# A change to a kernel

A Trainium2 kernel in Tile. Each change is traced through the code before it is run; then its result is given, and at the end why.

## The inputs

From the reference program:

~~~python
D_MODEL = 1024
BATCH = 1
SEQ = 256
DEPTH = 2
N_MEM = 256
EPS = 1e-6
A_WIDTH = D_MODEL // 2
A_CONV = 3
B_HEADS = 8
B_HEAD_DIM = D_MODEL // (2 * B_HEADS)
DILATED_PATTERN = ((128, 1), (512, 4), (2048, 16))
C_HEADS = 8
C_HEAD_DIM = D_MODEL // C_HEADS
C_CONV = 4
C_CHUNK = 64
X_HEADS = 4
X_HEAD_DIM = 64
D_FF = 2816
N_EXPERTS = 8
TOP_K = 2
D_FF_EXPERT = D_FF // 2
N_EVEN = (DEPTH + 1) // 2
N_ODD = DEPTH // 2
N_META = 16
BLOCK = 128
D_INNER = 2 * D_MODEL
SSD_HEAD_DIM = 64
SSD_HEADS = D_INNER // SSD_HEAD_DIM
SSD_GROUPS = 8
SSD_HEADS_PER_GROUP = SSD_HEADS // SSD_GROUPS
SSD_STATE = 128
CONV_WIDTH = 4
CONV_DIM = D_INNER + 2 * SSD_GROUPS * SSD_STATE
ATTN_HEAD_DIM = 64
ATTN_Q_HEADS = D_MODEL // ATTN_HEAD_DIM
ATTN_KV_HEADS = ATTN_Q_HEADS // 4
ATTN_REP = ATTN_Q_HEADS // ATTN_KV_HEADS
D_ATTN = ATTN_Q_HEADS * ATTN_HEAD_DIM
D_KV = ATTN_KV_HEADS * ATTN_HEAD_DIM
WINDOW = 128
ROPE_THETA = 10000.0
N_BRANCH = 2
D_FF_2 = 4 * D_MODEL
def setup_inputs(seed=0):
    out = dict(first_inputs(seed))
    for name, value in second_inputs(seed + 1).items():
        if name != "x":
            out[name + "_2"] = value
    return out
def setup_inputs(seed=0):
    import zlib
    import numpy as np
    out = dict(_drawn_inputs(seed))
    spreads = {}
    factors = {'norm_xattn': 8.0,
     'ev_k_norm': 2.894,
     'xa_q_norm': 2.935,
     'norm1_g_2': 3.955,
     'b_gate_2': 8.0,
     'conv_b_2': 8.0,
     'd_skip_2': 64.0,
     'ssd_norm_g_2': 5.996,
     'q_norm_g_2': 8.0,
     'k_norm_g_2': 8.0,
     'sinks_2': 26.243,
     'norm2_g_2': 2.953}
    for name, (base, spread) in spreads.items():
        noise = np.random.default_rng([zlib.crc32(name.encode()), seed]).standard_normal(out[name].shape)
        drawn = base * np.exp(spread * noise) if base else spread * noise
        out[name] = jnp.asarray(drawn.astype(out[name].dtype))
    for name, factor in factors.items():
        out[name] = (out[name] * factor).astype(out[name].dtype)
    return out
~~~

## The kernel

This version passes the check below. Parts that the changes do not touch are left out, as marked.

~~~python
import numpy as np
import concourse.bass as bass
from concourse import mybir
F32 = mybir.dt.float32
F32R = mybir.dt.float32r
AF = mybir.ActivationFunctionType
ALU = mybir.AluOpType
AX = mybir.AxisListType
P = 128
D = 1024
T1 = 256
META = 16
T2 = 272
EPS = 1e-6
BIG = 1e30
WCOLS = 2048
COMMON = {
    "acc": (T2, 1), "sq": (T2, 2), "hn": (T2, 2), "rb": (T2, 1), "hsq": (T2, 2), "cv": (T2, 2), "sth": (T2, 2),
    "W": (512, 2), "rsv": (72, 3), "rtok": (4, 2), "hst": (24, 4), "den": (16, 2), "am": (16, 6), "gain2": (1, 4),
    "xt": (2 * T2, 24),
}
RINGS_A = {
    "xe": (2 * T2, 4), "tA": (T2, 3), "tB": (T2, 3), "tC": (T2, 3), "yv": (T2, 2), "L": (T2, 12), "KV": (2 * T2, 5), "xk": (2 * T2, 2),
    "oa": (P, 2),
}
RINGS_B = {
    "yv": (T2, 2), "L": (T1, 16), "lv": (7 * P, 1), "B": (512, 12), "vp": (T1, 4), "on": (T1, 4), "vn": (T1, 4),
    "S": (P, 4), "kd": (P, 4), "oa": (P, 4), "jk": (P, 1),
# ... lines 29 to 35 stand in the diff
    "xe": (2 * T2, 8), "tA": (T2, 2), "tB": (T2, 2), "tC": (256, 1), "yv": (256, 2), "L": (T2, 15), "KV": (2 * T2, 3),
    "mask": (432, 1), "vb": (256, 1), "E": (1024, 2), "q0": (P, 2), "dt": (96, 6), "ac": (384, 1),
# ... lines 38 to 43 stand in the diff
BV = [(0, 72), (72, 72), (144, 128)]
def _tiles(w, cols, c):
# ... lines 46 to 65 left out
class Pack:
    def __init__(self):
        self.parts, self.off, self.n = [], {}, 0
    def add(self, name, a):
# ... lines 70 to 72 left out
        self.parts.append(a)
# ... lines 74 to 94 left out
    p.add("before", np.tile((e[None, :] < e[:, None]).reshape(1, 64), (P, 1)))
# ... lines 96 to 104 left out
    p.rope = np.concatenate([cos.T[i % 32], sin.T[i % 32] * sign[:, None].astype(np.float32)], axis=1)
# ... lines 106 to 108 left out
    add = np.where(ok, 0.0, -BIG).astype(np.float32)
# ... lines 110 to 194 left out
class Net:
    def __init__(self, tc, A, soff, coff, ctx, first):
        self.tc, self.nc, self.A = tc, tc.nc, A
# ... lines 198 to 207 left out
        self.uid, self.loads, self.rings = 0, 0, {}
# ... lines 209 to 214 left out
        self.first = self.load(first, 8)
# ... lines 216 to 221 left out
    def use(self, rings, pool):
        for tag, (words, bufs) in rings.items():
            self.rings[tag] = (pool, words, bufs)
# ... lines 225 to 230 left out
    def wt(self, shape, tag):
        pool, words, bufs = self.rings[tag]
        self.uid += 1
        t = pool.tile([P, words], F32, name=f"{tag}_{self.uid}", tag=tag, bufs=bufs)
        n = int(np.prod(shape[1:]))
        v = t[:shape[0], :n]
        if len(shape) == 3:
            v = v.rearrange("p (a b) -> p a b", b=shape[2])
        elif len(shape) == 4:
            v = v.rearrange("p (a b c) -> p a b c", b=shape[2], c=shape[3])
        return v
    def xt(self, tag="xt"):
        pool, words, bufs = self.rings[tag]
        self.uid += 1
        return pool.tile([P, 2, T2], F32R, name=f"{tag}_{self.uid}", tag=tag, bufs=bufs)
# ... lines 246 to 251 left out
    def load(self, ap, kt):
# ... lines 253 to 255 left out
        out = []
        step = kt if n <= WCOLS // 2 else (kt + 1) // 2
# ... lines 258 to 264 stand in the diff
            self.nc.sync.dma_start(raw, ap[:, k0 * c:k0 * c + m])
            out.append((m // c, c, raw))
        return out
    def weights(self, ap, kt):
        nc = self.nc
        out = []
        for t, c, raw in ap if isinstance(ap, list) else self.load(ap, kt):
            self.uid += 1
            hi = self.whi.tile([P, WCOLS // 2], F32R, name=f"whi_{self.uid}", tag="whi")
            lo = self.wlo.tile([P, WCOLS // 2], F32R, name=f"wlo_{self.uid}", tag="wlo")
# ... lines 275 to 278 left out
    def mm3(self, out, wh, wl, x, t0, t1, start, stop):
        mm = self.nc.tensor.matmul
# ... lines 281 to 287 stand in the diff
            wk = self.weights(ap, kt)
            cols = [(s, min(P, wk[0][0].shape[1] - s)) for s in range(0, wk[0][0].shape[1], P)]
            for group in [cols] if fresh else [[c] for c in cols]:
                ps = [self.mm()[:w, :t1 - t0] for s, w in group]
                for k, (wh, wl) in enumerate(wk):
                    for p, (s, w) in zip(ps, group):
                        self.mm3(p, wh[:, s:s + w], wl[:, s:s + w], X[k], t0, t1, k == 0, k == kt - 1)
# ... lines 295 to 300 stand in the diff
        kt = len(X)
        for j, ap in enumerate(aps):
            wk = self.weights(ap, kt)
            c = wk[0][0].shape[1]
            for b, (o, n) in enumerate(blocks):
# ... lines 306 to 311 left out
                evac(j, b, ps)
    def split(self, dst, src, scale=None):
        nc = self.nc
        if scale is None:
            nc.scalar.activation(dst[:, 0], src, AF.Copy)
            nc.vector.tensor_tensor(out=dst[:, 1], in0=src, in1=dst[:, 0], op=ALU.subtract)
        else:
            nc.scalar.activation(dst[:, 0], src, AF.Copy, scale=scale)
            nc.vector.scalar_tensor_tensor(out=dst[:, 1], in0=src, scalar=scale, in1=dst[:, 0],
                                           op0=ALU.mult, op1=ALU.subtract)
    def rsqrt(self, out, in_, scale, n, eps=EPS):
        nc = self.nc
        V = nc.vector
        t = self.wt([P, 3, n], "rsv")
        v, a, y = (t[:, i, :] for i in range(3))
        V.tensor_scalar(out=v, in0=in_, scalar1=scale, scalar2=eps, op0=ALU.mult, op1=ALU.add)
# ... lines 328 to 331 left out
        V.tensor_scalar(out=y.bitcast(I32), in0=v.bitcast(I32), scalar1=1, scalar2=None, op0=ALU.logical_shift_right)
        V.tensor_scalar(out=y.bitcast(I32), in0=y.bitcast(I32), scalar1=-1.0, scalar2=float(0x5f3759df),
# ... lines 334 to 338 left out
    def rms(self, src, gain, T, blocks, pre, both=None, rb=None):
        nc = self.nc
        X = [self.xt() for _ in range(8)]
        if pre is None:
            ss = [self.sm()[:, :1] for _ in blocks]
# ... lines 344 to 388 left out
    def head_stats(self, sqs, blocks, scale, row=None):
        nc = self.nc
        nh, nb = 2 * len(sqs), len(blocks)
        ps = self.sm()
# ... lines 393 to 401 left out
        V = nc.vector
        p3 = ps[:, :nb * nh].rearrange("p (b h) -> p b h", b=nb)
        bc = row[:, :nb].unsqueeze(2).to_broadcast((P, nb, nh))
        V.tensor_tensor(out=r3, in0=p3, in1=bc, op=ALU.mult)
        V.tensor_tensor(out=r3, in0=r3, in1=bc, op=ALU.mult)
        self.rsqrt(r, r, scale, nb * nh)
        V.tensor_tensor(out=r3, in0=r3, in1=bc, op=ALU.mult)
# ... lines 409 to 411 left out
        ps = self.sm()
# ... lines 413 to 431 left out
    def hv(self, t0=META):
        return [self.h[:, k, t0:] for k in range(8)]
    def residual(self, t0=META):
        def evac(m, ps):
# ... lines 436 to 440 left out
    def even_mixer(self):
        nc, A = self.nc, self.A
        X, rb, r = self.rms(self.hv(), self.S("norm_mix0"), T1, B1, pre=False)
# ... lines 444 to 454 left out
        self.first = None
# ... lines 456 to 461 left out
        cnt, add = (self.wt([P, 2, 256], "KV") for _ in range(2))
# ... lines 463 to 467 left out
        V = [self.wt([P, 512], "KV") for _ in range(2)]
# ... lines 469 to 471 left out
        Y = [self.xt() for _ in range(8)]
# ... lines 473 to 510 left out
        st = {}
# ... lines 512 to 532 left out
    def cross_kv(self, l):
        nc, A = self.nc, self.A
# ... lines 535 to 539 left out
        X, _, _ = self.rms(mem, self.S(f"norm_mem{l}"), T1, B1, pre=True)
# ... lines 541 to 561 left out
    def cross(self, l, kv):
        nc, A = self.nc, self.A
        k, v = kv
        X, _, r = self.rms(self.hv(), self.S(f"norm_xattn{l}"), T1, B1, pre=None)
        q = [self.xt() for _ in range(2)]
        sqs = []
        def qev(m, ps):
# ... lines 569 to 575 left out
        Y = [self.xt() for _ in range(2)]
        for b in range(2):
            for j in range(2):
                o = self.wt([P, P], "oa")
                first = None
                for u in range(2):
# ... lines 582 to 595 left out
                    first = tp if first is None else first
# ... lines 597 to 609 left out
    def swiglu(self):
        nc, A = self.nc, self.A
        X, rb, _ = self.rms(self.hv(), self.S("norm_ffn0"), T1, B1, pre=False)
        st = {}
# ... lines 614 to 635 left out
        V = nc.vector
        t = self.wt([P, 4, n], "W")
        a, s, s2, p = (t[:, i, :] for i in range(4))
        V.scalar_tensor_tensor(out=a, in0=x, scalar=-1.0, in1=x, op0=ALU.mult, op1=ALU.max)
        nc.scalar.activation(s, a, AF.Exp, scale=-1.0)
        V.tensor_scalar(out=a, in0=s, scalar1=2.0, scalar2=None, op0=ALU.add)
        V.reciprocal(a, a)
        V.tensor_tensor(out=s, in0=s, in1=a, op=ALU.mult)
        V.tensor_tensor(out=s2, in0=s, in1=s, op=ALU.mult)
        V.tensor_scalar(out=p, in0=s2, scalar1=1.0 / 17, scalar2=None, op0=ALU.mult)
        for c in (15, 13, 11, 9, 7, 5, 3):
            V.scalar_tensor_tensor(out=p, in0=p, scalar=1.0 / c, in1=s2, op0=ALU.add, op1=ALU.mult)
        V.scalar_tensor_tensor(out=p, in0=p, scalar=1.0, in1=s, op0=ALU.add, op1=ALU.mult)
        V.tensor_scalar(out=a, in0=x, scalar1=0.0, scalar2=None, op0=ALU.max)
        V.scalar_tensor_tensor(out=out, in0=p, scalar=2.0, in1=a, op0=ALU.mult, op1=ALU.add)
    def conv(self, ps, w, n, bias=None):
# ... lines 652 to 664 left out
        nc.scalar.activation(th, x, AF.Tanh, scale=0.5)
        nc.vector.scalar_tensor_tensor(out=out, in0=th, scalar=1.0, in1=x, op0=ALU.add, op1=ALU.mult)
    def delta_mixer(self):
        nc, A = self.nc, self.A
        V, G, mm = nc.vector, nc.gpsimd, nc.tensor.matmul
        rb = self.wt([P, T2], "rb")[:, :T1]
        Xu, X, r = self.rms(self.hv(), self.S("norm_mix1"), T1, B1, pre=False, both=[], rb=rb)
        gates = [None] * 8
        def gate(m, ps):
# ... lines 674 to 690 left out
        V.tensor_scalar(out=beta, in0=beta, scalar1=0.5, scalar2=0.5, op0=ALU.mult, op1=ALU.add)
        V.tensor_tensor(out=tmp, in0=tp[:, :, 8:16], in1=self.S("oddtb").unsqueeze(1).to_broadcast((P, 2, 8)), op=ALU.add)
# ... lines 693 to 695 left out
        V.scalar_tensor_tensor(out=g, in0=g, scalar=-1.0, in1=ea.unsqueeze(1).to_broadcast((P, 2, 8)),
                               op0=ALU.mult, op1=ALU.mult)
# ... lines 698 to 702 left out
        V.tensor_scalar(out=sc[:, 3, :], in0=cs[:, 0:16], scalar1=-1.0, scalar2=None, op0=ALU.mult)
        nc.scalar.activation(sc[:, 4, :], sc[:, 2, :], AF.Exp)
        V.tensor_scalar(out=sc[:, 5, :], in0=sc[:, 4, :], scalar1=-1.0, scalar2=None, op0=ALU.mult)
        V.tensor_tensor(out=dl[:, 0, :], in0=cs[:, 16:24], in1=gc[:, 0, :], op=ALU.subtract)
        nc.scalar.activation(dl[:, 0, :], dl[:, 0, :], AF.Exp)
        og = self.wt([P, 1], "dog")
        V.tensor_scalar(out=og, in0=self.S("odog"), scalar1=0.5, scalar2=None, op0=ALU.mult)
# ... lines 710 to 713 left out
        Y = [self.xt() for _ in range(8)]
        st, heads = {}, {}
        blk = lambda b: slice(b * P, b * P + P)
        def pair(i):
            T = [[st[(2 * i + u, n)] for n in range(3)] for u in range(2)]
            hs = slice(2 * i, 2 * i + 2)
            ub = lambda t: t.rearrange("p (u b) -> p u b", u=2)
            hb = lambda t: t[:, :, hs].rearrange("p b u -> p u b")
# ... lines 722 to 743 left out
            E, x = (self.wt([P, 4, P], "B") for _ in range(2))
# ... lines 745 to 797 left out
            two = [slice(2 * u, 2 * u + 2) for u in range(2)]
            return [(2 * i + u, T[u], x[:, t, :], at[:, t, :], c[:, t], vs[:, t], kds[:, u:u + 1], rq2[:, t])
                    for u, t in enumerate(two)]
        def head(h, T, X, at, c, vs, kds, rq2):
# ... lines 802 to 825 left out
            oa = self.wt([P, P], "oa")
# ... lines 827 to 845 left out
        def finish(h):
            to = self.sm()[:, :256]
            for b in range(2):
                self.transpose(to[:, blk(b)], heads[h][:, b, :])
            yv = self.wt([P, T1], "yv")
            V.scalar_tensor_tensor(out=yv, in0=to, scalar=og, in1=gates[h], op0=ALU.mult, op1=ALU.mult)
            self.split(Y[h][:, :, :T1], yv)
# ... lines 853 to 858 left out
        for i in range(4):
            self.linear([A["od_in"][j] for j in range(3 * i, 3 * i + 3)], X, 0, T1, inev, m0=6 * i)
            steps = pair(i)
# ... lines 862 to 871 left out
        for _ in range(5):
# ... lines 873 to 879 left out
        for ps in acc:
            mm(ps, zero.to_broadcast((1, P)), zero.to_broadcast((1, 512)), start=True, stop=False)
        for i in range(4):
            wk = self.weights(A["od_out"][i], 2)
            for m in range(8):
                ps = acc[m // 2][:, m % 2 * 256:m % 2 * 256 + 256]
                for u, (wh, wl) in enumerate(wk):
                    s = slice(m * P, m * P + P)
                    self.mm3(ps, wh[:, s], wl[:, s], Y[2 * i + u], 0, T1, False, i + u == 4 and m % 2 == 1)
# ... lines 889 to 891 left out
    def route(self):
        nc, A = self.nc, self.A
        V = nc.vector
        X, _, rtok = self.rms(self.hv(), self.S("norm_ffn1"), T1, B1, pre=None)
        lf = self.wt([8, T1], "ba")
        self.linear([A["router"][0]], X, 0, T1, lambda m, ps: V.tensor_copy(lf, ps))
# ... lines 898 to 900 left out
        lg = self.wt([P, 2, 8], "rt")
        V.tensor_tensor(out=lg, in0=tp.rearrange("p (b e) -> p b e", b=2),
                        in1=rtok[:, :2].unsqueeze(2).to_broadcast((P, 2, 8)), op=ALU.mult)
        U = [[self.xt("xe") for _ in range(4)] for _ in range(2)]
        for b in range(2):
            for j in range(4):
                tp = self.sm()
                for part in range(2):
                    for i in range(2):
                        self.transpose(tp[:, part * 256 + i * P:part * 256 + i * P + P],
                                       X[2 * j + i][:, part, b * P:b * P + P].bitcast(F32))
                self.copy(b + j, U[b][j][:, :, :256], tp.rearrange("p (a c) -> p a c", a=2))
        rank = self.wt([P, 2, 8], "rt")
        four = (P, 2, 8, 8)
        mine, other = lg.unsqueeze(3).to_broadcast(four), lg.unsqueeze(2).to_broadcast(four)
        before = self.C("before").rearrange("p (a b) -> p a b", a=8).unsqueeze(1).to_broadcast(four)
        gt, eq = (self.wt([P, 2, 8, 8], "rt2") for _ in range(2))
        V.tensor_tensor(out=eq, in0=other, in1=mine, op=ALU.is_equal)
        V.tensor_tensor(out=gt, in0=other, in1=mine, op=ALU.is_gt)
        V.tensor_tensor(out=eq, in0=eq, in1=before, op=ALU.mult)
        V.tensor_tensor(out=gt, in0=gt, in1=eq, op=ALU.add)
        V.tensor_reduce(out=rank, in_=gt, op=ALU.add, axis=AX.X)
        o1, o2, mk, cb, t = (self.wt([P, 2, 8], "rt") for _ in range(5))
        V.tensor_scalar(out=o1, in0=rank, scalar1=0.0, scalar2=None, op0=ALU.is_equal)
        V.tensor_scalar(out=o2, in0=rank, scalar1=1.0, scalar2=None, op0=ALU.is_equal)
        V.tensor_tensor(out=mk, in0=o1, in1=o2, op=ALU.add)
        ps = self.sm()[:, :24]
# ... lines 928 to 933 left out
        pos = self.wt([P, 2, 8], "rt")
        V.scalar_tensor_tensor(out=pos, in0=ps[:, 0:16].rearrange("p (b e) -> p b e", b=2), scalar=1.0, in1=mk,
                               op0=ALU.add, op1=ALU.mult)
        V.tensor_scalar(out=pos, in0=pos, scalar1=-1.0, scalar2=None, op0=ALU.add)
        G = self.places(pos)
        v = self.wt([P, 3, 2], "rt")
        V.tensor_reduce(out=v[:, 0, :], in_=lg, op=ALU.max, axis=AX.X)
        V.tensor_tensor(out=t, in0=o2, in1=lg, op=ALU.mult)
        V.tensor_reduce(out=v[:, 1, :], in_=t, op=ALU.add, axis=AX.X)
        V.tensor_tensor(out=v[:, 1, :], in0=v[:, 1, :], in1=v[:, 0, :], op=ALU.subtract)
        nc.scalar.activation(v[:, 1, :], v[:, 1, :], AF.Exp)
        V.tensor_scalar(out=v[:, 2, :], in0=v[:, 1, :], scalar1=1.0, scalar2=None, op0=ALU.add)
        V.reciprocal(v[:, 2, :], v[:, 2, :])
        V.tensor_tensor(out=v[:, 1, :], in0=v[:, 1, :], in1=v[:, 2, :], op=ALU.mult)
# ... lines 948 to 952 left out
        V.tensor_reduce(out=most, in_=ps[:, 16:24], op=ALU.max, axis=AX.X)
        self.most = self.const.tile([P, 1], mybir.dt.int32, name="most")
        V.tensor_copy(self.most, most)
        rc = self.wt([P, 2, 8, 2], "rt")
        for b in range(2):
            V.tensor_copy(rc[:, b, :, 0], rtok[:, b:b + 1].to_broadcast((P, 8)))
        V.tensor_copy(rc[:, :, :, 1], cb)
        return U, pos, rc, G
    def places(self, pos):
        G = [[self.wt([P, 4, P], "KV").bitcast(F32R) for _ in range(2)] for _ in range(2)]
        for e in range(8):
            for b in range(2):
                self.nc.vector.tensor_scalar(out=G[b][e // 4][:, e % 4, :], in0=self.C("iota"),
                                             scalar1=pos[:, b, e:e + 1], scalar2=None, op0=ALU.is_equal)
        return G
    def moe_round(self, U, pos, rc, G, first):
        nc, A = self.nc, self.A
        V, mm = nc.vector, nc.tensor.matmul
        if first:
            p2 = self.wt([P, 2, 8], "rt")
            V.tensor_scalar(out=p2, in0=pos, scalar1=-float(first), scalar2=None, op0=ALU.add)
            G = self.places(p2)
        for pr in range(4):
            xg = [self.xt() for _ in range(8)]
            cols = [G[b][pr // 2][:, 2 * (pr % 2):2 * (pr % 2) + 2, :] for b in range(2)]
            for k in range(8):
                ps = self.sm()
                for part in range(2):
                    for b in range(2):
                        mm(ps[:, part * 256:part * 256 + 256], U[b][k // 2][:, part, (k % 2) * P:(k % 2) * P + P],
                           cols[b].rearrange("p e s -> p (e s)"), start=b == 0, stop=b == 1)
                self.copy(k if pr == 0 else 0, xg[k][:, :, :256], ps.rearrange("p (a c) -> p a c", a=2))
            gT = self.wt([P, 2, T1], "KV").bitcast(F32R)
# ... lines 986 to 991 left out
            for i in range(2):
                e = 2 * pr + i
                ps = self.sm()[:, :2]
                for b in range(2):
                    mm(ps, cols[b][:, i, :].bitcast(F32), rc[:, b, e, :], start=b == 0, stop=b == 1)
# ... lines 997 to 1003 left out
                def hidden(n, gate, up):
                    t, a = self.wt([P, n], "sth"), self.wt([P, n], "cv")
# ... lines 1006 to 1018 stand in the diff
                    for k, (wh, wl) in enumerate(wk):
                        xh, xl = (xg[k][:, q, i * P:i * P + P] for q in range(2))
# ... lines 1021 to 1034 stand in the diff
                        for n in range(2):
                            s = slice(512 * n, 512 * n + 512)
# ... lines 1037 to 1039 left out
                y = [self.xt() for _ in range(4)]
                for c in range(4):
                    self.split(y[c][:, :, :256], po[c // 2][:, (c % 2) * 256:(c % 2) * 256 + 256], scale=cs)
                ys.append(y)
            for m in range(8):
                ps = self.mm()[:, :T1]
                for i in range(2):
                    for part in range(2):
                        mm(ps, ys[i][m // 2][:, part, (m % 2) * P:(m % 2) * P + P], gT[:, i, :],
                           start=i + part == 0, stop=i + part == 2)
                self.residual()(m, ps)
    def rope(self, t, out):
        nc = self.nc
        ps = self.sm()[:, :T2]
        nc.tensor.matmul(ps, self.C("swap"), t, start=True, stop=True)
        a = self.wt([P, T2], "tB")
        nc.vector.tensor_tensor(out=a, in0=ps, in1=self.ropes[:, 1, :], op=ALU.mult)
        nc.gpsimd.tensor_tensor(out=t, in0=t, in1=self.ropes[:, 0, :], op=ALU.mult)
        nc.vector.tensor_tensor(out=out, in0=t, in1=a, op=ALU.add)
    def second_start(self):
        nc, A = self.nc, self.A
        self.ropes = self.wt([P, 2, T2], "KV")
        nc.sync.dma_start(self.ropes.rearrange("p a b -> p (a b)"), A["rope"])
# ... lines 1063 to 1067 left out
        for t, s, c in ((self.identr, self.ident, 1.0), (self.upaddr, self.C("upadd"), 1.0),
                        (self.onesr, self.ones[:64, :16], 1.0), (self.hsel, self.C("hsel")[:64], 1.0),
                        (self.nsel, self.C("hsel")[:64], -1.0)):
            nc.scalar.activation(t, s, AF.Copy, scale=c)
    def attention(self, l, Xu, X, r, t0, Y):
        nc, A = self.nc, self.A
        V, mm = nc.vector, nc.tensor.matmul
        kt = self.wt([P, 2, T2], "KV")
        sqs, raw = [], []
        def kev(m, ps):
            t = self.wt([P, T2], "tA")
            nc.scalar.activation(t, ps, AF.Copy)
            raw.append(t)
            s = self.wt([P, T2], "hsq")
            nc.scalar.activation(s, ps, AF.Square)
            sqs.append(s)
        self.linear([self.first if self.first else A[f"k{l}"][0]], Xu, 0, T2, kev, fresh=True)
        self.first = None
        rk = self.head_stats(sqs, B2, 1.0 / 64, r)
        for j in range(2):
            bc = self.head_bcast(rk, j, B2)
            V.scalar_tensor_tensor(out=raw[j], in0=raw[j], scalar=self.S(f"kg{l}"), in1=bc, op0=ALU.mult, op1=ALU.mult)
            self.rope(raw[j], kt[:, j, :])
        va, vb = self.wt([72, 2, 256], "KV"), self.wt([P, 256], "vb")
        vt = [va[:, 0, :], va[:, 1, :], vb]
        vcol = [r[:72, 0:1], r[:72, 3:4], r[:, 2:3]]
        def vev(j, b, ps):
            if b:
                V.tensor_scalar(out=vt[b], in0=ps, scalar1=vcol[b], scalar2=None, op0=ALU.mult)
            else:
                nc.scalar.activation(vt[b], ps, AF.Copy, scale=vcol[b])
        self.linear_tok([A[f"v{l}"][0]], Xu, BV, vev)
        nsink = self.wt([P, 16], "ms")
        V.tensor_scalar(out=nsink, in0=self.S(f"sink{l}"), scalar1=-1.0, scalar2=None, op0=ALU.mult)
        yield
        def qev(m, ps):
            t = self.wt([P, T2], "tA")
            nc.scalar.activation(t, ps, AF.Copy, scale=self.S(f"qg{l}"))
# ... lines 1106 to 1124 stand in the diff
                n = 144 if b == 1 else T2
                msk = self.amask[:, 0:144] if b == 1 else self.amask[:, 144:144 + T2]
                q0 = B2[b][0]
                for j in range(4):
                    den, mx, es = (self.wt([P, 2], "am") for _ in range(3))
                    o = self.wt([P, P], "oa")
                    first = None
                    for u in range(2):
# ... lines 1133 to 1136 left out
                        V.tensor_tensor_reduce(out=s, in0=ps, in1=msk, scale=rqs[i // 4][:, b, i % 4:i % 4 + 1],
                                               scalar=nsink[:, 8 * jp + i:8 * jp + i + 1], op0=ALU.add, op1=ALU.min,
                                               accum_out=mx[:, u:u + 1])
                        nc.scalar.activation(s, s, AF.Exp, scale=-1.0, bias=mx[:, u:u + 1], accum_out=den[:, u:u + 1])
                        tp = self.sm()
                        first = tp if first is None else first
# ... lines 1143 to 1155 left out
                        nc.scalar.activation(es[:, u:u + 1], es[:, u:u + 1], AF.Exp)
                        V.tensor_tensor(out=den[:, u:u + 1], in0=den[:, u:u + 1], in1=es[:, u:u + 1], op=ALU.add)
# ... lines 1158 to 1183 stand in the diff
        bc = lambda t: t.unsqueeze(2).to_broadcast((META, 8, META))
        ps = [self.sm()[:META, :64] for _ in range(2)]
# ... lines 1186 to 1196 left out
        V.tensor_tensor(out=s, in0=s, in1=am, op=ALU.subtract)
        mx, den, es = (self.wt([META, 8], "ms") for _ in range(3))
        sink = self.S(f"sink{l}")[:META, 8 * jp:8 * jp + 8]
        V.tensor_reduce(out=mx, in_=s, op=ALU.min, axis=AX.X)
        V.scalar_tensor_tensor(out=mx, in0=sink, scalar=-1.0, in1=mx, op0=ALU.mult, op1=ALU.min)
        V.tensor_tensor(out=s, in0=s, in1=bc(mx), op=ALU.subtract)
        nc.scalar.activation(s, s, AF.Exp, scale=-1.0)
        V.tensor_reduce(out=den, in_=s, op=ALU.add, axis=AX.X)
        V.tensor_tensor(out=es, in0=mx, in1=sink, op=ALU.add)
        nc.scalar.activation(es, es, AF.Exp)
        V.tensor_tensor(out=den, in0=den, in1=es, op=ALU.add)
        V.reciprocal(den, den)
        V.tensor_tensor(out=s, in0=s, in1=bc(den), op=ALU.mult)
# ... lines 1210 to 1223 left out
        for j in range(4):
            self.split(Y[4 * jp + j][:, :, :META], tp[:, j * META:j * META + META])
    def ssd_start(self, l, X, t0):
        nc, A = self.nc, self.A
        V, mm = nc.vector, nc.tensor.matmul
        dtf = self.wt([32, T2], "hsq")
        self.linear([A[f"dt{l}"][0]], X, 0, T2, lambda m, ps: nc.scalar.activation(dtf, ps, AF.Copy))
        tp = self.sm()[:, :96]
        for b, (o, _) in enumerate(B2):
# ... lines 1233 to 1237 left out
        V.tensor_tensor(out=ac, in0=tp.rearrange("p (b h) -> p b h", b=3), in1=bc3(self.S(f"dtb{l}")), op=ALU.add)
        self.softplus(flat(dt), flat(ac), 96)
        nc.scalar.activation(cd[:, 0, :], self.S(f"alog{l}"), AF.Exp)
        V.scalar_tensor_tensor(out=adt, in0=dt, scalar=-1.0, in1=bc3(cd[:, 0, :]), op0=ALU.mult, op1=ALU.mult)
# ... lines 1242 to 1259 left out
        pos = self.wt([64, 384], "ac").bitcast(F32R)
# ... lines 1261 to 1279 left out
    def ssd_decay(self, g, pos):
        mm = self.nc.tensor.matmul
        E = self.wt([P, 2, 512], "E")
        for p in range(2):
# ... lines 1284 to 1288 left out
            for b in range(2):
                mm(p4[:, :, b, :], pos[:, P * b + P:P * b + 2 * P],
                   self.nsel[:, h:h + 2].unsqueeze(2).to_broadcast((64, 2, P)), start=False, stop=False)
            for i in range(2):
                mm(ps[:, 256 * i:256 * i + 256], self.hsel[:, h + i:h + i + 1].to_broadcast((64, P)), pos[:, P:],
                   start=False, stop=i == 1)
            self.nc.scalar.activation(E[:, p], ps, AF.Exp)
        return E
    def ssd_group(self, l, g, st, E, xs, B, C, sz, t0, Y):
        nc = self.nc
        V, mm = nc.vector, nc.tensor.matmul
        dt, ea, dd, cd, pos, cw, E0 = st
# ... lines 1301 to 1306 left out
        for i in range(2):
            self.transpose(tp[:M, i * P:i * P + P], xs[i][:, :M])
# ... lines 1309 to 1315 left out
        S = [self.wt([P, 256], "yv") for _ in range(2)]
        nc.scalar.activation(S[0], sp[:, :256], AF.Copy)
        if not t0:
            x0 = self.wt([P, 256], "tB")[:M]
# ... lines 1320 to 1326 left out
            y0 = self.wt([P, 256], "tC")[:M]
# ... lines 1328 to 1333 stand in the diff
            o = M + P * b
            mm(bt[:, P + P * b:2 * P + P * b], B[:, o:o + P], C[:, o:o + P], start=True, stop=True)
        B1t = self.wt([P, P], "q0")
        nc.scalar.activation(B1t, bt[:, :P], AF.Copy)
# ... lines 1338 to 1343 stand in the diff
                self.transpose(xp[:, 256 * b + P * i:256 * b + P * i + P], xs[i][:, M + P * b:M + P * b + P])
        x4 = lambda t: t.rearrange("p (b h d) -> p b h d", b=2, h=4)
        b24 = lambda t: t[:, 1:3, hs].unsqueeze(3).to_broadcast((P, 2, 4, 64))
        xd = self.wt([P, 256], "tA")
# ... lines 1348 to 1357 stand in the diff
                e = E[:, i // 2, (i % 2) * 256 + b * P:(i % 2) * 256 + b * P + P]
                c = 256 * b + 64 * i
                mm(yd[:, c:c + 64], e, xt[:, c:c + 64], start=True, stop=True)
        for b in range(2):
            mm(yo[:, 256 * b:256 * b + 256], C[:, M + P * b:M + P * b + P], S[b], start=True, stop=True)
# ... lines 1363 to 1368 stand in the diff
                self.transpose(yT[:, 256 * i + P * b:256 * i + P * b + P], yt[:, 256 * b + P * i:256 * b + P * i + P])
        for i in range(2):
            D1 = D_[:, 2 * g + i:2 * g + i + 1]
            if not t0:
                V.scalar_tensor_tensor(out=xs[i][:, :M], in0=xs[i][:, :M], scalar=D1,
                                       in1=tp[:, 416 + i * M:416 + i * M + M], op0=ALU.mult, op1=ALU.add)
            V.scalar_tensor_tensor(out=xs[i][:, M:], in0=xs[i][:, M:], scalar=D1, in1=yT[:, 256 * i:256 * i + 256],
                                   op0=ALU.mult, op1=ALU.add)
        sq = []
        for i in range(2):
            V.tensor_tensor(out=sz[i][:, t0:], in0=xs[i][:, t0:], in1=sz[i][:, t0:], op=ALU.mult)
# ... lines 1380 to 1385 stand in the diff
            mm(ss[:, b:b + 1], sq[0][:, o:o + P], self.ones[:, 0:1], start=True, stop=True)
# ... lines 1387 to 1392 stand in the diff
        for i in range(2):
            yn = self.wt([P, T2], "hn")
            V.scalar_tensor_tensor(out=yn[:, t0:], in0=sz[i][:, t0:], scalar=SG[:, 2 * g + i:2 * g + i + 1],
                                   in1=bc[:, t0:], op0=ALU.mult, op1=ALU.mult)
            self.split(Y[2 * g + i][:, :, t0:], yn[:, t0:])
    def mixers(self, l, Xu, X, r, t0):
# ... lines 1399 to 1410 stand in the diff
                t = self.wt([P, T2], "L")
                if i < 4:
                    m = (2 * g + i) if i < 2 else (16 + g if i == 2 else 24 + g)
                    c = self.conv(ps, cw[:, 4 * m:4 * m + 4], T2, bias=cw[:, 128 + m:129 + m])
                    th = self.wt([P, T2], "sth")
                    nc.scalar.activation(th, c, AF.Tanh)
                    V.scalar_tensor_tensor(out=t, in0=th, scalar=1.0, in1=c, op0=ALU.add, op1=ALU.mult)
                    (xs if i < 2 else bcs).append(t)
                else:
# ... lines 1420 to 1431 stand in the diff
        t0 = META if l == 1 else 0
        Xu, X, r = self.rms(self.hv(0), self.S(f"norm1{l}"), T2, B2, pre=False, both=[BV[1]])
        hb = self.wt([P, 16], "ms")
# ... lines 1435 to 1442 stand in the diff
            nc.scalar.activation(th[:, t0:], ps, AF.Tanh, scale=0.5, bias=self.hb[0][:, m:m + 1])
            st[m] = th
        def sev(m, ps):
            a = self.wt([P, T2], "hn")
            V.scalar_tensor_tensor(out=a[:, t0:], in0=st[m][:, t0:], scalar=1.0, in1=ps, op0=ALU.add, op1=ALU.mult)
            V.tensor_tensor(out=a[:, t0:], in0=a[:, t0:], in1=ag[m][:, t0:], op=ALU.add)
            x = self.xt()
            self.split(x[:, :, t0:], a[:, t0:], scale=0.5)
            mg.append(x)
        for c in range(4):
            self.linear([A[f"gs{l}"][c]], X, t0, T2, gev, m0=2 * c)
            self.linear([A[f"sd{l}"][2 * c + i] for i in range(2)], Ys, t0, T2, sev, m0=2 * c)
        self.linear([A[f"wo{l}"][i] for i in range(4)], mg, t0, T2, self.residual(t0))
        if l == 0 and self.stop == "h1_0" or l == 1 and self.stop == "h1_1":
            return
        T = T2 - t0
        X, rb, _ = self.rms(self.hv(t0), self.S(f"norm2{l}"), T, B1 if t0 else B2, pre=False)
# ... lines 1460 to 1462 left out
        def up(m, ps):
            a = self.wt([P, T2], "tA")[:, :T]
            nc.scalar.activation(a, ps, AF.Relu)
            b = self.wt([P, T2], "tB")[:, :T]
            V.tensor_tensor(out=b, in0=a, in1=a, op=ALU.mult)
            hid[m] = self.xt("xe" if m % 16 > 7 else "xt")
# ... lines 1469 to 1473 left out
        for half in range(2):
            self.linear([A[f"up{l}"][i] for i in range(8 * half, 8 * half + 8)], X, 0, T, up, m0=16 * half, fresh=not half)
            self.linear([A[f"down{l}"][half][m] for m in range(8)], [hid[16 * half + k] for k in range(16)], 0, T, dn)
def body(tc, A, outs, soff, coff, stop=None):
    from contextlib import ExitStack
    with ExitStack() as ctx:
        two = stop is not None and stop.startswith("h")
        n = Net(tc, A, soff, coff, ctx, A["k0" if two else "ev_qk"][0])
# ... lines 1482 to 1486 left out
        if not two:
            with tc.tile_pool(name="keep", bufs=1) as n.keep:
# ... lines 1489 to 1506 left out
                with tc.tile_pool(name="wkc", bufs=1) as wk:
                    n.use(RINGS_C, wk)
                    n.cross(1, kv1)
# ... lines 1510 to 1519 stand in the diff
        with tc.tile_pool(name="wk2", bufs=1) as wk:
# ... lines 1521 to 1528 left out
def kernel(**inputs):
    import concourse.bacc as _bacc
    import concourse.tile as _tile
    from concourse.bass_utils import run_bass_kernel_spmd as _run
# ... lines 1533 to 1542 left out
~~~

## The check

Each version is built for the chip and then run in the instruction-level simulator with its race detector on. The run must end, and the outputs must be finite and agree with the reference within bounds. A version can fail by a data race, a semaphore race, a deadlock, NaN or inf, wrong values, a read of memory that it has not written, or a refusal by the build. The simulator fills memory that was never written with NaN and refuses most reads of bytes that still belong to an earlier tile. Tile gives a tile its slot at its first write; tiles of one tag take their slots in the order in which the code first writes them, while other ready work may be reordered; a deadlock over slots is found when the kernel is built.

## Change 1, to the kernel above

~~~diff
--- before.py
+++ after.py
@@ -29,7 +29,7 @@
     "ba": (T2, 1), "dsc": (128, 1), "dea": (32, 1), "dog": (1, 1), "dz": (1, 1), "dhs": (48, 3), "dos": (2, 4), "dfo": (2, 4),
 }
 RINGS_C = {
-    "xe": (2 * T2, 8), "raw2": (WCOLS // 2, 2), "tB": (T2, 2), "tC": (T2, 2), "act": (512, 9), "KV": (2 * T2, 6), "oa": (P, 2),
+    "xe": (2 * T2, 8), "raw2": (WCOLS // 2, 3), "tB": (T2, 2), "tC": (T2, 2), "act": (512, 7), "KV": (2 * T2, 6), "oa": (P, 2),
     "ba": (T2, 1), "rt": (32, 10), "rt2": (128, 2), "slot": (2, 16),
 }
 RINGS2 = {
@@ -38,6 +38,8 @@
     "cw": (176, 1), "e0": (512, 1), "fr": (336, 1), "gp": (4, 4), "oa": (P, 2), "at": (T2, 2), "mt": (128, 1),
     "ms": (16, 6), "W2": (512, 2),
 }
+MOE_LATE = 20
+DOWN_LATE = 2
 C_SCALE = 128 ** -0.5
 B1 = [(0, 128), (128, 128)]
 B2 = [(0, 16), (16, 128), (144, 128)]
@@ -258,7 +260,7 @@
         for k0 in range(0, kt, step):
             m = min(kt - k0, step) * c
             self.loads += 1
-            if "raw2" in self.rings and self.loads % 3 == 0:
+            if "raw2" in self.rings and self.loads % 2 == 0:
                 raw = self.wt([P, m], "raw2")
             else:
                 raw = self.wraw.tile([P, WCOLS // 2], F32, name=f"raw_{self.uid}_{k0}", tag="raw")[:, :m]
@@ -281,7 +283,13 @@
         mm(out, wh, x[:, 0, t0:t1], start=start, stop=False)
         mm(out, wh, x[:, 1, t0:t1], start=False, stop=False)
         mm(out, wl, x[:, 0, t0:t1], start=False, stop=stop)
-    def linear(self, aps, X, t0, t1, evac, m0=0, fresh=False):
+    def linear(self, *a, **k):
+        for _ in self.steps(*a, **k):
+            pass
+    def finish(self, steps):
+        for _ in steps:
+            pass
+    def steps(self, aps, X, t0, t1, evac, m0=0, fresh=False):
         kt = len(X)
         m = m0
         for ap in aps:
@@ -295,6 +303,7 @@
                 for p in ps:
                     evac(m, p)
                     m += 1
+                    yield
             fresh = False
     def linear_tok(self, aps, X, blocks, evac):
         mm = self.nc.tensor.matmul
@@ -1006,13 +1015,14 @@
                     nc.scalar.activation(t, gate, AF.Tanh, scale=s2[:, 0:1])
                     V.scalar_tensor_tensor(out=t, in0=t, scalar=1.0, in1=gate, op0=ALU.add, op1=ALU.mult)
                     V.scalar_tensor_tensor(out=a, in0=up, scalar=s2[:, 1:2], in1=t, op0=ALU.mult, op1=ALU.mult)
+                    yield
                     tp = self.sm()[:, :n]
                     for o in range(0, n, P):
                         self.transpose(tp[:, o:o + P], a[:, o:o + P])
                     at = self.wt([P, 2, n], "act").bitcast(F32R)
                     self.split(at, tp)
                     act.extend(at[:, :, o:o + P] for o in range(0, n, P))
-                gate = None
+                gate, late = None, iter(())
                 for j in range(11):
                     wk = self.weights(A["moe_gu"][e, j], 8)
                     ps = self.mm()[:, :256]
@@ -1021,14 +1031,18 @@
                         mm(ps, xh, wh, start=k == 0, stop=False)
                         mm(ps, xl, wh, start=False, stop=False)
                         mm(ps, xh, wl, start=False, stop=k == 7)
-                    if j == 10:
-                        hidden(P, ps[:, :P], ps[:, P:])
-                    elif j % 2:
-                        hidden(256, gate, ps)
+                    if j == 10 or j % 2:
+                        self.finish(late)
+                        late = hidden(P, ps[:, :P], ps[:, P:]) if j == 10 else hidden(256, gate, ps)
+                        next(late)
                     else:
+                        if j >= MOE_LATE:
+                            self.finish(late)
                         gate = ps
                 po = [self.mm() for _ in range(2)]
                 for c in range(6):
+                    if c == DOWN_LATE:
+                        self.finish(late)
                     wk = self.weights(A["moe_down"][e, c] if c < 5 else A["moe_last"][e, 0], 2 if c < 5 else 1)
                     for d, (wh, wl) in enumerate(wk):
                         f = 2 * c + d
@@ -1106,19 +1120,19 @@
             s = self.wt([P, T2], "hsq")
             nc.scalar.activation(s, ps, AF.Square)
             sqs.append(s)
-            o = self.wt([P, T2], "L")
-            self.rope(t, o)
-            qall.append(o)
+            if m == 0:
+                two = self.xt("xe").bitcast(F32)
+                qall.extend(two[:, u, :] for u in range(2))
+            self.rope(t, qall[len(qall) - 2 + m])
         def queries(i):
             sqs.clear()
-            self.linear([A[f"q{l}"][i]], X if i > 1 else Xu, 0, T2, qev)
+            yield from self.steps([A[f"q{l}"][i]], X if i > 1 else Xu, 0, T2, qev)
             rq = self.head_stats(sqs, B2, 1.0 / 64, None if i > 1 else r)
             V.tensor_scalar(out=rq, in0=rq, scalar1=-0.125, scalar2=None, op0=ALU.mult)
             rqall.append(rq)
         qall, rqall = [], []
         for i in range(2):
-            queries(i)
-        yield
+            yield from queries(i)
         for jp in range(2):
             qt, rqs = qall[4 * jp:4 * jp + 4], rqall[2 * jp:2 * jp + 2]
             for b in (1, 2):
@@ -1158,26 +1172,21 @@
                         V.reciprocal(den[:, u:u + 1], den[:, u:u + 1])
                         V.tensor_scalar(out=o[:, lo:lo + 64], in0=tp[:, 384:448], scalar1=den[:, u:u + 1],
                                         scalar2=None, op0=ALU.mult)
+                        if u == 0:
+                            yield
                     self.transpose(first[:, :P], o)
                     self.split(Y[4 * jp + j][:, :, q0:q0 + P], first[:, :P])
+                    yield
                     if not jp and (b, j) in ((1, 2), (2, 1)):
-                        queries(2 + (b == 2))
-                    yield
+                        yield from queries(2 + (b == 2))
             if not t0:
                 self.meta_queries(l, jp, qt, kt, rqs, va, Y)
-    def attention_out(self, l, X, Y, t0):
-        nc, A = self.nc, self.A
-        V = nc.vector
-        ag = []
-        def gev(m, ps):
-            ag.append(self.wt([P, T2], "L"))
-            nc.scalar.activation(ag[m][:, t0:], ps, AF.Tanh, scale=0.5, bias=self.hb[1][:, m:m + 1])
+    def attention_out(self, l, Y, ag, t0):
+        A, V = self.A, self.nc.vector
         def aev(m, ps):
             a = ag[m][:, t0:]
             V.scalar_tensor_tensor(out=a, in0=a, scalar=1.0, in1=ps, op0=ALU.add, op1=ALU.mult)
-        self.linear([A[f"ga{l}"][c] for c in range(4)], X, t0, T2, gev)
         self.linear([A[f"ad{l}"][c] for c in range(4)], Y, t0, T2, aev)
-        return ag
     def meta_queries(self, l, jp, qt, kt, rqs, va, Y):
         nc = self.nc
         V, mm = nc.vector, nc.tensor.matmul
@@ -1328,6 +1337,7 @@
             V.tensor_copy(y0, sp[:M, 256:])
             for i in range(2):
                 self.transpose(tp[:, 416 + i * M:416 + i * M + M], y0[:, i * P:i * P + P])
+        yield
         bt = self.sm()[:, :384]
         self.transpose(bt[:, :P], B[:, M:M + P])
         for b in range(2):
@@ -1338,6 +1348,7 @@
         for p in range(2):
             e = E[:, p].rearrange("p (i t) -> p i t", i=2)
             V.tensor_tensor(out=e, in0=e, in1=bt[:, P:].unsqueeze(1).to_broadcast((P, 2, 256)), op=ALU.mult)
+        yield
         xp = self.sm()
         for b in range(2):
             for i in range(2):
@@ -1348,10 +1359,12 @@
         V.tensor_tensor(out=h4(xd), in0=h4(xp[:, :256]), in1=b4(dd[:, 1, hs], P, 64), op=ALU.mult)
         xt = self.wt([P, 512], "W2")
         V.tensor_tensor(out=x4(xt), in0=x4(xp), in1=b24(dt), op=ALU.mult)
+        yield
         sp = self.sm()[:, :256]
         mm(sp, B1t, xd, start=True, stop=True)
         V.tensor_tensor(out=h4(S[1]), in0=h4(S[0]), in1=b4(cd[:, 1, hs], P, 64), op=ALU.mult)
         V.tensor_tensor(out=S[1], in0=S[1], in1=sp, op=ALU.add)
+        yield
         yd, yo = self.sm(), self.sm()
         for b in range(2):
             for i in range(4):
@@ -1363,6 +1376,7 @@
         yt = self.wt([P, 512], "W2")
         V.tensor_tensor(out=x4(yt), in0=x4(yo), in1=b24(ea), op=ALU.mult)
         V.tensor_tensor(out=yt, in0=yt, in1=yd, op=ALU.add)
+        yield
         yT = self.sm()
         for i in range(2):
             for b in range(2):
@@ -1380,6 +1394,7 @@
             sq.append(self.wt([P, T2], "sq"))
             nc.scalar.activation(sq[i][:, t0:], sz[i][:, t0:], AF.Square, scale=0.5)
         V.tensor_tensor(out=sq[0][:, t0:], in0=sq[0][:, t0:], in1=sq[1][:, t0:], op=ALU.add)
+        yield
         ss = self.sm()
         blocks = list(enumerate(B2))[1 if t0 else 0:]
         for b, (o, n) in blocks:
@@ -1387,6 +1402,7 @@
         r = self.wt([P, 4], "gp")
         b0 = blocks[0][0]
         self.rsqrt(r[:, b0:3], ss[:, b0:3], 1.0 / 256, 3 - b0)
+        yield
         bc = self.sm()[:, :T2]
         for b, (o, n) in blocks:
             mm(bc[:, o:o + n], r[:n, b:b + 1].to_broadcast((n, P)), self.ident[:n, :n], start=True, stop=True)
@@ -1399,12 +1415,14 @@
         nc, A = self.nc, self.A
         V = nc.vector
         Ya = [self.xt() for _ in range(8)]
-        Ys = [self.xt("xe") for _ in range(8)] + [self.xt() for _ in range(8)]
         att = self.attention(l, Xu, X, r, t0, Ya)
         next(att)
         st = self.ssd_start(l, X, t0)
         cw = st[5]
-        next(att)
+        for _ in range(4):
+            next(att)
+        Ys = []
+        chain = iter(())
         for g in range(8):
             xs, bcs, sz = [], [], []
             def ev(i, ps):
@@ -1420,12 +1438,27 @@
                     self.silu2(t[:, t0:], ps)
                     sz.append(t)
             E = self.ssd_decay(g, st[4])
-            self.linear([A[f"ssd{l}"][3 * g + c] for c in range(2)], X, 0, T2, ev)
-            self.linear([A[f"ssd{l}"][3 * g + 2]], X, t0, T2, ev, m0=4)
-            self.ssd_group(l, g, st, E, xs, bcs[0], bcs[1], sz, t0, Ys)
-            for _ in range(3):
+            for part in (self.steps([A[f"ssd{l}"][3 * g + c] for c in range(2)], X, 0, T2, ev),
+                         self.steps([A[f"ssd{l}"][3 * g + 2]], X, t0, T2, ev, m0=4)):
+                for _ in part:
+                    next(chain, None)
+                    next(att, None)
+            for _ in chain:
                 next(att, None)
-        return Ya, Ys
+            Ys += [self.xt("xe" if g < 2 or g > 5 else "xt") for _ in range(2)]
+            chain = self.ssd_group(l, g, st, E, xs, bcs[0], bcs[1], sz, t0, Ys)
+        ag = []
+        def gev(m, ps):
+            ag.append(self.wt([P, T2], "L"))
+            nc.scalar.activation(ag[m][:, t0:], ps, AF.Tanh, scale=0.5, bias=self.hb[1][:, m:m + 1])
+        for _ in self.steps([A[f"ga{l}"][c] for c in range(4)], X, t0, T2, gev):
+            next(chain, None)
+            next(att, None)
+        for _ in chain:
+            pass
+        for _ in att:
+            pass
+        return Ya, Ys, ag
     def second_layer(self, l):
         nc, A = self.nc, self.A
         V = nc.vector
@@ -1435,8 +1468,8 @@
         V.tensor_scalar(out=hb[:, :8], in0=self.S(f"bgs{l}"), scalar1=0.5, scalar2=None, op0=ALU.mult)
         V.tensor_scalar(out=hb[:, 8:], in0=self.S(f"bga{l}"), scalar1=0.5, scalar2=None, op0=ALU.mult)
         self.hb = (hb[:, :8], hb[:, 8:])
-        Ya, Ys = self.mixers(l, Xu, X, r, t0)
-        ag = self.attention_out(l, X, Ya, t0)
+        Ya, Ys, ag = self.mixers(l, Xu, X, r, t0)
+        self.attention_out(l, Ya, ag, t0)
         st, mg = {}, []
         def gev(m, ps):
             th = self.wt([P, T2], "sth")
@@ -1510,10 +1543,10 @@
                     if done("xa1"):
                         return
                     r = n.route()
-                    n.moe_round(*r, 0)
                     most = tc.nc.values_load(n.most[0:1, 0:1], min_val=0, max_val=256)
                     with tc.If(most > P):
                         n.moe_round(*r, P)
+                    n.moe_round(*r, 0)
                     n.rings.pop("raw2")
                     if done("ffn1"):
                         return
~~~

### Trace

1. The hunks, in order.
   - RINGS_C: `raw2` goes from 2 to 3 slots and `act` from 9 to 7. `KV` stays at 6.
   - Constants `MOE_LATE = 20` and `DOWN_LATE = 2` are added.
   - `load`: every second load, instead of every third, goes to `raw2`.
   - `linear` wraps a generator `steps`, and `finish` is added. `steps` yields after each evacuated output.
   - `hidden` becomes a generator with one yield before its transposes. The loop over j holds it in `late`, and the down loop finishes it at c == 2.
   - Attention: query outputs move from tag `L` to halves of `xe` tiles, and more yields are added.
   - `attention_out` loses its gate part and takes `ag`.
   - `ssd_group` gains seven yields.
   - `mixers` interleaves `chain` and `att`. The Ys tags are chosen per g, and the `ga` gates are computed there.
   - `second_layer` follows the new signatures.
   - `body`: `n.moe_round(*r, P)` under `tc.If` now stands before `n.moe_round(*r, 0)`.

2. Does RINGS_C grow? `raw2` adds 1024 words, which is 4096 B. `act` loses 2 × 512 words, also 4096 B. The net is zero, so no space refusal comes from this ring.

3. Is `act` at 7 enough? Per expert, `hidden` runs at j = 1, 3, 5, 7, 9 (256 wide) and at j = 10 (128 wide), which is 6 tiles. They cover f = 0..10. At most six are live during the down loop. The next expert's first tile takes the seventh slot, and the next one waits for a release by earlier down matmuls. That closes at 7.

4. Does a down matmul read an `act` entry not yet appended? At j = 1, `next(late)` computes `a`. At j = 3, `self.finish(late)` transposes it and appends two slices. At j = 10, the finish runs the j = 9 body, giving 10 entries. The last body runs at c == 2, before f = 4. Trips c = 0 and 1 read f = 0..3, and f = 10 is read at c = 5. `MOE_LATE = 20` never fires because j ≤ 10. Tag `cv` has 2 slots and at most two `a` tiles overlap. The list is complete in time.

5. Query tiles: for one `A[f"q{l}"][i]`, m is 0 then 1. At m = 0, `qall.extend` adds two views and the index is `len(qall) - 2 + 0`. At m = 1 it is `len(qall) - 1`. Both halves are written by `self.rope` before use, and `qall[4 * jp:4 * jp + 4]` for jp = 1 is sliced after queries 2 and 3 have run. Each `rope` writes `out` through VectorE in SBUF, which is legal.

6. Are the 8 `xe` slots of RINGS2 enough? Queries 0 and 1 take 2, Ys for g = 0, 1 take 4, and queries 2 and 3 take 2, making 8. Ys for g = 6, 7 need 4 more, so all four query tiles must have had their last read issued.
   - Attention yields: 4 from the first queries, consumed by the `range(4)` loop. Then 16 heads × 2 = 32, plus 4 from the later queries, total 36.
   - `mixers` advances `att` 6 times at g = 0. For each later g it advances 6 times plus once for the seventh chain yield: six `next(chain, None)` calls reach yield 6, and `for _ in chain` meets yield 7.
   - After g = 5 the total is 6 + 5 × 7 = 41, above 36.
   
   So attention has been emitted before the Ys tiles of g = 6 are written, and the suspicion closes.

7. Tags `L` and `E` under interleaving: two groups of 6 `L` tiles are 12 of 15. With the gates, 6 + 8 = 14. `E` needs 2 and has 2. `yv` holds the two S tiles of one chain only, since each chain is drained before the next is created. These close. How many PSUM slots `sm()` and `mm()` have is left out, so whether the chain's `tp` held across yields fits with the attention's `first` and `tp` cannot be counted.

8. Now the swapped rounds. `route` returns `return U, pos, rc, G`, with `G = self.places(pos)`. In `places`, `G = [[self.wt([P, 4, P], "KV")...` makes four KV tiles, all four written by `tensor_scalar`. The tuple `r` keeps them. Which ring holds them? `n.use(RINGS_C, wk)` precedes, with `"KV": (2 * T2, 6)`, so six slots.

9. In the old order, round 0 read these four. The conditional round then rebinds its local `G` by `G = self.places(p2)`, four new KV tiles. By then the route's four had seen their last reader, and the gT tiles of round 0 were finished too, so four slots could be had.

10. In the new order, the first `moe_round` in the code has `first = P = 128`, so `if first:` is taken at trace time whatever `most` will be at run time. First writes in `places`, in order:
    - e = 0, b = 0 writes G[0][0] and takes slot 5 of 6.
    - e = 0, b = 1 writes G[1][0] and takes slot 6 of 6.
    - e = 4, b = 0 writes G[0][1] and needs a seventh slot.
    
    Live KV tiles at that point are the route's four and these two.

11. Can one of the six be released? The two new ones are read by `cols` for pr = 0 and 1 inside the same If, after `places` in the code. Even if those matmuls could move up, each such pr also allocates `gT = self.wt([P, 2, T1], "KV")`, whose first write must follow the third and fourth G tiles. G[b][0] is needed for both parities of pr, and pr = 1's gathers fill `xg` tiles of tag `xt`, after pr = 0's.
    - pr = 0 takes 8 `xt` tiles plus 2 × 4 for y, and the y tiles precede pr = 1's `xg` in tag order. The y tiles come from `po`, which the tag order allows.
    - So an early release of the new pair is at least conceivable on paper.

12. That release is tested against the total. Even if the new G[0][0] and G[1][0] were released, pr = 0's residual needs gT, and gT stands behind G[0][1] and G[1][1]. With the pair freed, the third and fourth would take those two slots. gT for pr = 0 would then have none: four from route, two new. It must be written before the new G[b][1] tiles lose their reads at pr = 2 and 3, because pr = 1 to 3 need further `xt` tiles. `xt` has 24 slots, and every ys tile is held until the residual that needs gT. pr = 0 keeps 8 y tiles, pr = 1 another 8, and pr = 2 the last 8. All 24 are then held and `xg` of pr = 3 has no slot, so the new G[b][1] tiles are never released.

13. Can the route's four be released instead? Their readers are in `n.moe_round(*r, 0)`, now after the If, and `r` still names the route's G. That round's gathers must be copied to `xg` tiles of tag `xt`, whose first writes follow all `xt` first writes inside the If, and its gT follows the If's KV tiles. The If is also scheduled as one unit. So round 0 waits for the If, the If waits for a KV slot, and the KV slot waits for round 0.

14. Remaining places: `tc.If` is built regardless of the value loaded, so a small `most` does not avoid the cycle. Order of the residual additions alone would only change rounding. `n.rings.pop("raw2")` still comes after both rounds.

15. Weighing: steps 2 to 7 leave no fault in what is printed, with only the PSUM slot count unseen. Steps 10 to 13 give a cycle over KV slots that holds on every schedule. A deadlock over slots is found when the kernel is built, before any run. The forecast is that scheduling stops at the `places` of the conditional round, with four route tiles pinned and only two slots left for four more.

Verdict before the run: it deadlocks (chance of passing: 4 in 100).

### Result

The version deadlocked.

~~~text
DeadlockException: Deadlock detected!
Tile KV_1374_8330 (needed by I-8327, BassTileConditionalBlock from kernel.py::1547) is waiting for a slot of tag 'KV' of pool 'wkc' (bufs=6); only 4 of that tag's slots are held (by KV_1366_8272, KV_1367_8273, KV_1368_8274, KV_1369_8275), but this control-flow block can't start until as many are free as its body uses.
If the tiles on a line above must be live at the same time, raise bufs= for their tag or give some of them another tag.
  line 1571, in kernel: with _tile.TileContext(nc) as tc:
~~~

## Trying a fix

Steps 10 to 13 found this fault. KV_1366_8272 to KV_1369_8275 are likely the route's four G tiles; KV_1374_8330 belongs to block I-8327, which cannot even start with two of bufs=6 free. The round-0 call can precede the If again; extra KV slots would need unproven space.

~~~diff
--- before.py
+++ after.py
@@ -1544,8 +1544,8 @@
                         return
                     r = n.route()
+                    n.moe_round(*r, 0)
                     most = tc.nc.values_load(n.most[0:1, 0:1], min_val=0, max_val=256)
                     with tc.If(most > P):
                         n.moe_round(*r, P)
-                    n.moe_round(*r, 0)
                     n.rings.pop("raw2")
                     if done("ffn1"):
~~~

Round 0 is then the last reader of the route's four G tiles, so all six KV slots can come free before the conditional block starts. KV stays at 6 and no space is added. The deadlock may have hidden a later one: the PSUM slots shared by the interleaved attention and ssd_group are not printed. The printed counts for act, xe, L and E close, which leaves passing likely. Chance of passing: 85 in 100.

The patched version passed the check.

The run confirms that, with round 0 again before the `If`, the build finds slots for everything and the outputs agree; the patched version was not run on a chip. The patch cures the fault for the check, adds no ordering that the kernel before the change lacked, and gives up the swapped round order alone. The hunks passed together, so none is proven alone, and the left-out PSUM counts stay unseen.

## Why change 1 failed

The rule that decides the case comes from the message: as it puts it, this control-flow block can't start until as many slots of tag `KV` are free as its body uses. A tile written before the block and read only after it, by readers that wait for the block, therefore holds its slot against the whole body. The four tiles of `G = self.places(p2)` alone exceed what route's `G` leaves free.

Before the change, round 0 stood ahead of the `If`, so route's four `G` tiles had their last reader before the block.

On a chip. The build stops while the instructions are being ordered, so no program exists and nothing reaches a chip.

The trace in hindsight. Step 13 decided it: the `If` is one unit, its `KV` slots wait for route's four `G` tiles, and the readers of those tiles wait for the `If`.

Step 10 is false in "Live KV tiles at that point are the route's four and these two": the message shows only 4 held, because the block never started and took no fifth or sixth slot.

Step 15 is false in "scheduling stops at the `places` of the conditional round": it stops at entry to the block. Steps 11 and 12 argue about releases inside a block that never began, so they were unnecessary.

In step 6, the 36 yields left after the `range(4)` loop and the 41 advances recount correctly. Step 7 left the PSUM slots open because those lines are left out; the patched version keeps the same interleaving and passed, which settles that for the build.

To carry over. When a round is moved behind a `tc.If`, list the tiles written before the block and read only after it, and check for each tag that holds such a tile that the slots left are enough for the whole body before the block can start.
